# A change to a kernel

A Trainium2 kernel in Tile. Each change is traced through the code before it is run; then its result is given, and at the end why.

## The inputs

From the reference program:

~~~python
D_MODEL = 2048
BATCH = 1
SEQ = 256
DEPTH = 1
CTX_LEN = 256
GRID_W = 64
EPS = 1e-6
MLA_HEADS = 8
MLA_Q_RANK = 512
MLA_KV_RANK = 256
MLA_NOPE = 128
MLA_ROPE = 64
MLA_V = 128
MLA_SCALE = (MLA_NOPE + MLA_ROPE) ** -0.5
ROPE_BASE = 10000.0
Q_BLOCK = 128
DN_HEADS = 8
DN_DK = 128
DN_DV = 128
DN_QKV = DN_HEADS * (2 * DN_DK + DN_DV)
CONV_W = 5
CHUNK = 64
PEER_HEADS = 8
PEER_KEYS = 128
PEER_EXPERTS = PEER_KEYS * PEER_KEYS
PEER_QDIM = 256
PEER_TOPK = 16
PEER_BLOCK = 64
IN_SIZES = (MLA_Q_RANK, MLA_KV_RANK, MLA_ROPE, DN_QKV, DN_HEADS * DN_DV,
            DN_HEADS, DN_HEADS, DN_HEADS, DN_HEADS, D_MODEL, D_MODEL)
D_IN = sum(IN_SIZES)
IN_POINTS = tuple(int(p) for p in np.cumsum(IN_SIZES)[:-1])
kernel_name = 'hybrid_mla_gdn_peer_block'
_drawn_inputs = setup_inputs
def setup_inputs(seed: int = 0) -> dict:
    key = jax.random.key(seed)
    ks = jax.random.split(key, 26)
    f32 = jnp.float32
    L, D = DEPTH, D_MODEL
    def nrm(k, shape, scale=1.0):
        return jax.random.normal(k, shape, f32) * scale
    dt = jnp.exp(jax.random.uniform(ks[14], (L, 2, DN_HEADS), f32, math.log(1e-3), math.log(1e-1)))
    return {
        'x': nrm(ks[0], (BATCH, SEQ, D)),
        'c': nrm(ks[1], (BATCH, D)),
        'ctx': nrm(ks[2], (BATCH, CTX_LEN, D)),
        'c_ctx': nrm(ks[3], (D,)),
        'w_mod': nrm(ks[4], (L, D, 6 * D), 0.5 * D ** -0.5),
        'b_mod': nrm(ks[5], (L, 6 * D), 0.02),
        'norm1_w': 1.0 + nrm(ks[6], (L, D), 0.1),
        'w_in': nrm(ks[7], (L, D, D_IN), D ** -0.5),
        'mla_q_norm_w': 1.0 + nrm(ks[8], (L, MLA_Q_RANK), 0.1),
        'mla_kv_norm_w': 1.0 + nrm(ks[9], (L, MLA_KV_RANK), 0.1),
        'w_uq': nrm(ks[10], (L, MLA_Q_RANK, MLA_HEADS * (MLA_NOPE + MLA_ROPE)), MLA_Q_RANK ** -0.5),
        'w_ukv': nrm(ks[11], (L, MLA_KV_RANK, MLA_HEADS * (MLA_NOPE + MLA_V)), MLA_KV_RANK ** -0.5),
        'dn_conv_w': nrm(ks[12], (L, CONV_W, DN_QKV), CONV_W ** -0.5),
        'dn_a_log': jnp.log(jax.random.uniform(ks[13], (L, 2, DN_HEADS), f32, 1.0, 16.0)),
        'dn_dt_bias': dt + jnp.log(-jnp.expm1(-dt)),
        'dn_norm_w': 1.0 + nrm(ks[15], (L, DN_DV), 0.1),
        'w_branch_a': nrm(ks[16], (L, MLA_HEADS * MLA_V, D), (MLA_HEADS * MLA_V) ** -0.5),
        'w_branch_b': nrm(ks[17], (L, DN_HEADS * DN_DV, D), (DN_HEADS * DN_DV) ** -0.5),
        'w_out': nrm(ks[18], (L, D, D), D ** -0.5),
        'norm2_w': 1.0 + nrm(ks[19], (L, D), 0.1),
        'peer_w_q': nrm(ks[20], (L, D, PEER_HEADS * PEER_QDIM), D ** -0.5),
        'peer_sub_keys': nrm(ks[21], (L, 2, PEER_KEYS, PEER_QDIM // 2), (PEER_QDIM // 2) ** -0.5),
        'peer_u': nrm(ks[22], (L, PEER_EXPERTS, D), D ** -0.5),
        'peer_v': nrm(ks[23], (L, PEER_EXPERTS, D), PEER_HEADS ** -0.5),
        'final_norm_w': 1.0 + nrm(ks[24], (D,), 0.1),
    }
def setup_inputs(seed=0):
    import zlib
    import numpy as np
    out = dict(_drawn_inputs(seed))
    spreads = {}
    factors = {'ctx': 2.772,
     'b_mod': 3.751,
     'norm1_w': 2.863,
     'mla_q_norm_w': 8.0,
     'mla_kv_norm_w': 8.0,
     'w_uq': 3.422,
     'dn_a_log': 2.753,
     'dn_norm_w': 4.518,
     'norm2_w': 6.794,
     'peer_u': 2.672}
    for name, (base, spread) in spreads.items():
        noise = np.random.default_rng([zlib.crc32(name.encode()), seed]).standard_normal(out[name].shape)
        drawn = base * np.exp(spread * noise) if base else spread * noise
        out[name] = __import__('jax').numpy.asarray(drawn.astype(out[name].dtype))
    for name, factor in factors.items():
        out[name] = (out[name] * factor).astype(out[name].dtype)
    return out
~~~

## The kernel

This version passes the check below. Parts that the changes do not touch are left out, as marked.

~~~python
from contextlib import ExitStack
import numpy as np
import concourse.bass as bass
import concourse.tile as tile
from concourse import mybir
from concourse._compat import with_exitstack
F32 = mybir.dt.float32
F32R = mybir.dt.float32r
BF16 = mybir.dt.bfloat16
F16 = mybir.dt.float16
U32 = mybir.dt.uint32
AF = mybir.ActivationFunctionType
OP = mybir.AluOpType
AX = mybir.AxisListType
D = 2048
KB = 16
T = 256
TT = 512
NH = 8
EPS = 1e-6
# ... lines 21 to 27 stand in the diff
K_ID, K_IOTA, K_I16, K_PERSIST = 0, 128, 256, 272
A_PERM, A_DUPI, A_DUPP, A_COS, A_SIN, A_UF, A_UB, A_SEL = 0, 128, 256, 384, 640, 896, 1024, 1152
A_RM, N_CA = 1168, 1168 + 2 * 128
def shape_constants():
    i = np.arange(128)
    ck = np.zeros((128, K_PERSIST), np.float32)
    ck[:, K_ID:K_ID + 128] = np.eye(128)
    ck[:, K_IOTA:K_IOTA + 128] = i[None, :]
    ck[:, K_I16:K_I16 + 16] = np.arange(16)[None, :]
    ca = np.zeros((128, N_CA), np.float32)
    perm = np.zeros((128, 128), np.float32)
# ... lines 39 to 45 left out
    ca[:64, A_DUPI:A_DUPI + 128] = (i[None, :] % 64 == np.arange(64)[:, None])
    ca[:64, A_DUPP:A_DUPP + 128] = np.concatenate([perm[:64, :64]] * 2, axis=1)
    ca[:, A_UF:A_UF + 128] = (i[:, None] <= i[None, :])
    ca[:, A_UB:A_UB + 128] = (i[:, None] >= i[None, :])
    n = np.arange(T)
    inv = (np.float32(10000.0) ** (-np.arange(0, 32, 2, dtype=np.float32) / np.float32(32))).astype(np.float32)
    ang_r = ((n // 64).astype(np.float32)[:, None] * inv).astype(np.float32)
    ang_c = ((n % 64).astype(np.float32)[:, None] * inv).astype(np.float32)
    for p in range(128):
        d = p % 64
        a = (ang_r if d < 32 else ang_c)[:, d % 16]
        ca[p, A_COS:A_COS + T] = np.cos(a)
        ca[p, A_SIN:A_SIN + T] = np.sin(a)
# ... lines 59 to 63 left out
    for d in range(2):
        low = i[None, :] < i[:, None] if d == 0 else i[None, :] > i[:, None]
        ca[:, A_RM + d * 128:A_RM + (d + 1) * 128] = np.where(low, np.float32(NEG), np.float32(0.0))
    return ck, ca
def win_order():
    r = np.arange
    tiles = {"misc": np.concatenate([r(768, 832), r(4928, 4944), np.full(16, -1), r(4944, 4960), np.full(16, -1)])}
# ... lines 71 to 80 left out
        tiles["ga", i] = r(4960 + i * 128, 4960 + (i + 1) * 128)
        tiles["gb", i] = r(7008 + i * 128, 7008 + (i + 1) * 128)
# ... lines 83 to 85 left out
def col_tiles(w, cols):
# ... lines 87 to 91 left out
    return np.ascontiguousarray(g.reshape(k, 128, len(cols), 128).transpose(2, 1, 0, 3))
def layout(x, c, ctx, c_ctx, w_mod, b_mod, norm1_w, w_in, mla_q_norm_w, mla_kv_norm_w, w_uq, w_ukv, dn_conv_w,
           dn_a_log, dn_dt_bias, dn_norm_w, w_branch_a, w_branch_b, w_out, norm2_w, peer_w_q, peer_sub_keys,
           peer_u, peer_v, final_norm_w):
    a = {}
    tok = np.concatenate([ctx[0], x[0]], axis=0)
    a["xT"] = np.ascontiguousarray(tok.reshape(TT, KB, 128).transpose(2, 1, 0))
    cc = np.zeros((128, KB, 32), np.float32)
    cc[:, :, 0] = c[0].reshape(KB, 128).T
    cc[:, :, 1] = c_ctx.reshape(KB, 128).T
    a["cc"] = cc
    a["crow"] = np.ascontiguousarray(c[0].reshape(1, D))
    wm = w_mod[0]
    w1 = wm[:, :2 * D].reshape(KB, 128, 2, D)
    for q, (k0, k1) in enumerate(CHUNKS):
        n = (k1 - k0) * 128
        g = 512 // n
        a["wmod1_%d" % q] = np.ascontiguousarray(
            w1[..., k0 * 128:k1 * 128].reshape(KB // g, g, 128, 2 * n).transpose(0, 2, 1, 3)).reshape(KB // g, 128, 1024)
    a["wmod2"] = np.ascontiguousarray(wm[:, 2 * D:].T.reshape(64, 128, D))
    cols = np.zeros((128, N_COL), np.float32)
    cols[:, C_BMOD:C_BMOD + 96] = b_mod[0].reshape(96, 128).T
    cols[:, C_N1:C_N1 + 16] = norm1_w[0].reshape(16, 128).T
    cols[:, C_N2:C_N2 + 16] = norm2_w[0].reshape(16, 128).T
    cols[:, C_QN:C_QN + 4] = mla_q_norm_w[0].reshape(4, 128).T
    cols[:, C_KVN:C_KVN + 2] = mla_kv_norm_w[0].reshape(2, 128).T
    cols[:, C_CONV:C_CONV + 120] = dn_conv_w[0].reshape(5, 24, 128).transpose(2, 1, 0).reshape(128, 120)
    cols[:, C_DNW] = dn_norm_w[0]
    cols[64:80, C_ALOG] = dn_a_log[0].reshape(16)
    cols[64:80, C_DTB] = dn_dt_bias[0].reshape(16)
    a["cols"] = cols
    a["win"] = col_tiles(w_in[0], list(WIN.values())).reshape(len(WIN), 128, D)
    r = np.arange
    nope = [r(h * 192, h * 192 + 128) for h in range(8)]
    rope = [np.concatenate([r(h * 192 + 128, h * 192 + 192), r(h * 192 + 320, h * 192 + 384)]) for h in range(0, 8, 2)]
    order = nope[:4] + rope[:2] + nope[4:] + rope[2:]
    a["wuq"] = np.ascontiguousarray(
        col_tiles(w_uq[0], order).reshape(6, 2, 128, 4, 128).transpose(0, 2, 1, 3, 4)).reshape(6, 128, 1024)
    a["wukvk"] = np.ascontiguousarray(
        col_tiles(w_ukv[0], [r(h * 256, h * 256 + 128) for h in range(8)]).reshape(2, 4, 128, 2, 128)
        .transpose(0, 2, 1, 3, 4)).reshape(2, 128, 1024)
    vcols = np.concatenate([r(h * 256 + 128, h * 256 + 256) for h in range(8)])
    a["wukvv"] = np.ascontiguousarray(
        np.take(w_ukv[0], vcols, axis=1).reshape(2, 128, 2, 512).transpose(2, 1, 0, 3)).reshape(2, 128, 1024)
    full = [r(i * 128, (i + 1) * 128) for i in range(16)]
    a["wba"] = col_tiles(w_branch_a[0], full).reshape(16, 128, 1024)
    a["wbb"] = col_tiles(w_branch_b[0], full).reshape(16, 128, 1024)
# ... lines 139 to 145 stand in the diff
    return a
@with_exitstack
def tile_block(ctx: ExitStack, tc: tile.TileContext, I, out, dbg=None, upto=99):
    nc = tc.nc
    act, dve, pool, sp = nc.scalar, nc.vector, nc.gpsimd, nc.sync
    keep = {"on": False}
    class pe:
        @staticmethod
        def matmul(*a, **k):
            ins = nc.tensor.matmul(*a, **k)
            return tc.keep_in_program_order(ins) if keep["on"] else ins
        @staticmethod
        def transpose(*a, **k):
            ins = nc.tensor.transpose(*a, **k)
            return tc.keep_in_program_order(ins) if keep["on"] else ins
    L, R = "left", "right"
    dbg = dbg or (lambda name, ap: None)
    def open_pool(name, bufs=1, side=None, space=None):
        st = ExitStack()
        kw = {}
        if side is not None:
            kw["side"] = side
        if space is not None:
            kw["space"] = space
        ctx.callback(st.close)
        return st.enter_context(tc.tile_pool(name=name, bufs=bufs, **kw)), st
    act.preload_act_table_set("natural_log_exp_and_others")
    kp, _ = open_pool("kp", side=L)
    st = {"extra": None}
    st["pool"], st["stack"] = open_pool("stream", side=L)
    dram, _ = open_pool("dram", space=bass.MemoryType.DRAM)
    ps_open = []
    def psum_pool(name):
        if ps_open:
            ps_open.pop()[1].close()
        ps_open.append(open_pool(name, space=bass.MemoryType.PSUM))
    def bank(tag, bufs):
        return ps_open[0][0].tile([128, 512], F32, name="ps_" + tag, tag=tag, bufs=bufs)
    def mm_ps():
        return bank("mm", 2)
    def d_ps():
        return bank("d", 3)
    def r_ps():
        return bank("r", 2)
    def o_ps():
        return bank("o", 1)
    def load_raw(src, n=1024):
        raw = st["pool"].tile([128, 1024], F32, name="raw", bufs=4)
        dst = raw[:, :n]
        if len(src.shape) == 3:
            dst = dst.rearrange("p (a b) -> p a b", a=src.shape[1])
        sp.dma_start(dst, src)
        return raw[:, :n]
    cnt = {"lo": 0}
    def split(raw):
        ne = st["ne"] if st["extra"] is not None else 0
        p, n = (st["extra"], ne) if cnt["lo"] % (4 + ne) >= 4 else (st["pool"], 4)
        hi = p.tile([128, 512], F32R, name="hi", bufs=n)
        lo = p.tile([128, 512], F32R, name="lo", bufs=n)
        act.copy(hi, raw)
        cnt["lo"] += 1
        dve.tensor_tensor(lo, raw, hi.bitcast(F32), op=OP.subtract)
        return hi, lo
    def unit(src):
        raw = load_raw(src)
        return [split(raw[:, i:i + 512]) for i in range(0, raw.shape[-1], 512)]
    def mm3(o, lhs, rhs, start, stop, shared=False):
        lh, ll = lhs
        rh, rl = rhs
        pe.matmul(o, lh, rh, start=start, stop=False, skip_group_check=shared)
        pe.matmul(o, lh, rl, start=False, stop=False, skip_group_check=shared)
        pe.matmul(o, ll, rh, start=False, stop=stop, skip_group_check=shared)
    def blk(u, i):
        hi, lo = u[i // 4]
        i %= 4
        return hi[:, i * 128:(i + 1) * 128], lo[:, i * 128:(i + 1) * 128]
    ident = kp.tile([128, 128], F32, name="ck")
# ... lines 223 to 227 left out
    epsc = kp.tile([128, 1], F32, name="epsc")
    dve.memset(epsc, EPS)
    modc = kp.tile([128, 96], F32, name="modc")
    modx = kp.tile([128, 32], F32, name="modx")
    x1_d = dram.tile([2, 128, D], F32, name="x1_d")
# ... lines 233 to 238 left out
    crow_d = dram.tile([2, 1024], F32, name="crow_d")
    def rstd_of(o, ss, n, tmp, newton):
        act.activation(o, ss, AF.Ln, bias=epsc, scale=1.0 / n)
        act.activation(o, o, AF.Exp, scale=-0.5)
# ... lines 243 to 249 left out
        act.activation(o, o, AF.Exp, scale=-1.0)
        act.activation(o, o, AF.Ln, bias=1.0)
# ... lines 252 to 267 left out
    first = [load_raw(I["wmod1_0"][i]) for i in range(4)]
# ... lines 269 to 279 left out
    tmp0 = p0.tile([128, TT], F32, name="hf", bufs=2)
# ... lines 281 to 300 left out
    def early_load(q):
        k0, k1 = CHUNKS[q]
# ... lines 303 to 313 left out
    def h_part(q, o):
        k0, k1 = CHUNKS[q]
# ... lines 316 to 329 left out
        for k in range(k0, k1):
            hf = p0.tile([128, TT], F32, name="hf", bufs=2)
# ... lines 332 to 336 left out
    def early_mm(q, wq_):
        k0, k1 = CHUNKS[q]
        it = iter(wq_)
        for keys in EARLY:
            if q == 0:
                o = (d_ps, d_ps, d_ps, r_ps, r_ps, o_ps)[EARLY.index(keys)]()
                for i, key in enumerate(keys):
                    early[key] = o[:, i * T:i * T + T] if len(keys) > 1 else o
            for i, key in enumerate(keys):
                n = early[key].shape[-1]
                u = next(it)
                for kk in range(k0, k1):
                    s = slice((kk - k0) * 128, (kk - k0 + 1) * 128)
                    mm3(early[key], (u[0][:, s], u[1][:, s]), (h_hi[:, kk, TT - n:], h_lo[:, kk, TT - n:]),
                        kk == 0 and i == 0, kk == 15 and i == len(keys) - 1, len(keys) > 1)
                    yield
    def silu_row(i):
        x = load_raw(I["crow"][:, i * 1024:(i + 1) * 1024].to_broadcast([128, 1024]))
        t = st["pool"].tile([128, 1024], F32, name="raw", bufs=4)
        sigmoid_of(t, x)
        dve.tensor_tensor(st["crow"], x, t, op=OP.mult)
        pool.dma_start(crow_d[i:i + 1], st["crow"][0:1])
    nq = len(CHUNKS)
    bk = mm_ps()
    x_part(0)
    for _ in mod_mm(0, bk):
        pass
    for q in range(nq):
        nb = mm_ps() if q < nq - 1 else None
        gm = mod_mm(q + 1, nb) if q < nq - 1 else iter(())
        ge = early_mm(q - 1, early_load(q - 1)) if q > 0 else iter(())
        for _ in range(2):
# ... lines 369 to 376 left out
                next(gm, None)
        for g in (gm, ge):
            for _ in g:
                pass
    for _ in early_mm(nq - 1, early_load(nq - 1)):
        pass
    dbg("mod", modc[:, 0:32])
    dbg("h_hi", h_hi.bitcast(F32))
    dbg("h_lo", h_lo.bitcast(F32))
    st_0.close()
# ... lines 387 to 394 stand in the diff
                return
            m, i = mod_todo.pop(0)
            if (m, i) == (0, 1):
                silu_row(1)
            mod_part(m, i, *where)
            if i == 1 and m % 16 == 15:
                mod_sum(m - 15, m + 1)
    def mod_part(m, i, pool_=None):
        if pool_ is None:
            raw = load_raw(I["wmod2"][m, :, i * 1024:(i + 1) * 1024])
        else:
            raw = pool_.tile([128, 1024], F32, name="mraw", bufs=2)
            sp.dma_start(raw, I["wmod2"][m, :, i * 1024:(i + 1) * 1024])
        ins = dve.scalar_tensor_tensor(raw, raw, 1.0, st["crow"], op0=OP.mult, op1=OP.mult,
                                       accum_out=macc[:, m, i:i + 1])
        if pool_ is not None:
            tc.keep_in_program_order(ins)
    def mod_sum(m0, m1):
        mc = modc[:, 32 + m0:32 + m1]
        dve.tensor_tensor(mc, macc[:, m0:m1, 0], macc[:, m0:m1, 1], op=OP.add)
        dve.tensor_tensor(mc, mc, cols[:, C_BMOD + 32 + m0:C_BMOD + 32 + m1], op=OP.add)
    clock = {"t": 0.0}
    chains = []
    def start(g):
        chains.append([clock["t"], g])
    def tick(dt):
        clock["t"] += dt
        for c in list(chains):
            while c in chains and c[0] <= clock["t"] + 1e-6:
# ... lines 424 to 426 left out
                elif d > 0:
                    c[0] = clock["t"] + d
    def win_tile(key, n):
        if key in early:
            return early.pop(key)[:, :n]
        o = mm_ps()
        for i in range(2):
            u = unit(I["win"][WIN_AT[key], :, i * 1024:(i + 1) * 1024])
            mod_unit(MODS[0 if n == TT else 1][i])
            for k in range(8):
                kk = i * 8 + k
                mm3(o[:, :n], blk(u, k), (h_hi[:, kk, TT - n:], h_lo[:, kk, TT - n:]), kk == 0, kk == 15)
# ... lines 439 to 441 left out
    ct, st_ct = open_pool("ct", side=L)
    ckv_hi = ct.tile([128, 2, TT], F32R, name="ckvh")
    ckv_lo = ct.tile([128, 2, TT], F32R, name="ckvl")
    st["crow"] = ct.tile([128, 1024], F32, name="crow")
    dn, st_dn = open_pool("dn", side=L)
    st["extra"], st["ne"] = dn, 1
    silu_row(0)
    ka = dn.tile([128, A_RM - A_UF], F32, name="ka")
    pool.dma_start(ka, I["ca"][:, A_UF:A_RM])
    masks = dn.tile([128, 2, 128], BF16, name="masks")
    o1 = win_tile(("ga", 0), T)
    o2 = win_tile(("gb", 0), T)
    raw = load_raw(I["ca"][:, A_RM:A_RM + 256], 256)
    act.copy(masks, raw.rearrange("p (a b) -> p a b", a=2))
    rc = load_raw(I["ca"][:, A_DUPI:A_UF], A_UF - A_DUPI)
# ... lines 457 to 461 left out
    dve.tensor_copy(identb, ident)
# ... lines 463 to 469 left out
    def preconv(kind, h, n):
# ... lines 471 to 473 left out
        PRE_N.append(h)
        act.copy(pre[:, :s, 2:T + 2], o.rearrange("p (s t) -> p s t", s=s))
        PRE[kind, h] = pre
    def spill(o, dst, sigmoid):
        n = o.shape[-1]
        for i in range(0, n, T):
# ... lines 480 to 482 left out
            else:
                act.copy(g, o[:, i:i + T])
            act.dma_start(dst[..., i:i + T], g)
    fills = [(k, i) for i in range(1, 16) for k in ("ga", "gb")] + [("cq", i) for i in range(4)]
    def fill(n):
        for k, i in fills[:n]:
            if k == "cq":
                spill(win_tile((k, i), T), cq_d[:, i], False)
            else:
                spill(win_tile((k, i), T), gate_d[2 * i + (k == "gb")], True)
# ... lines 493 to 499 stand in the diff
    act.copy(mis[0:64], o[0:64])
    abm = dn.tile([128, TT], F32, name="sgm", bufs=2)
    ab2 = dn.tile([128, TT], F32, name="sgm", bufs=2)
    dtb = cols[64:96, C_DTB:C_DTB + 1]
    nea = dn.tile([128, 1], F32, name="nea")
    act.activation(nea[64:96], cols[64:96, C_ALOG:C_ALOG + 1], AF.Exp)
    dve.tensor_scalar(nea[64:96], nea[64:96], -1.0, None, op0=OP.mult)
    act.activation(abm[64:96], o[64:96], AF.Abs, bias=dtb)
    act.activation(abm[64:96], abm[64:96], AF.Exp, scale=-1.0)
    act.activation(abm[64:96], abm[64:96], AF.Ln, bias=1.0)
    act.activation(ab2[64:96], o[64:96], AF.Relu, bias=dtb)
    dve.tensor_tensor(abm[64:96], abm[64:96], ab2[64:96], op=OP.add)
# ... lines 512 to 514 left out
    for c in range(4):
        pe.transpose(pt[:, c * 64:(c + 1) * 64], abm[64:128, c * 128:(c + 1) * 128], ident[64:128, 64:128])
# ... lines 517 to 525 left out
    act.copy(krs[:, :T], pk[:, :T])
    dve.tensor_tensor(rt, pk2[:, :T], sin, op=OP.mult)
    dve.tensor_tensor(krs[:, T:], pk[:, T:], cos, op=OP.mult)
    dve.tensor_tensor(krs[:, T:], krs[:, T:], rt, op=OP.add)
# ... lines 530 to 535 left out
    sq2 = [dn.tile([128, TT], F32, name="sgm", bufs=2) for _ in range(2)]
    for i in range(2):
        act.activation(sq2[i], ck2[i], AF.Square)
    dve.tensor_tensor(sq2[0], sq2[0], sq2[1], op=OP.add)
# ... lines 540 to 543 left out
    for i in range(2):
        for j in range(2):
            g = dn.tile([128, T], F32, name="gst", bufs=2)
            sl = slice(j * T, (j + 1) * T)
# ... lines 548 to 604 left out
        act.activation(sg, sg, AF.Exp, scale=-0.5)
        dve.scalar_tensor_tensor(o, y, scale, sg, op0=OP.mult, op1=OP.mult)
# ... lines 607 to 609 left out
    def post(kind, h, n):
# ... lines 611 to 619 left out
        if kind == "v":
            pv = d_ps()
# ... lines 622 to 642 left out
    def stage_a(h):
# ... lines 644 to 651 left out
        kk = dn.tile([128, 4, 128], F32, name="kk", bufs=1)
# ... lines 653 to 659 left out
        qe, at, A = {}, {}, {}
# ... lines 661 to 686 left out
            at[d] = dn.tile([128, 2, 128], F32, name="at", bufs=4)
# ... lines 688 to 694 left out
    def solve(h):
        q = dn.tile([128, 32, 32], F32, name="qs", bufs=1)
# ... lines 697 to 699 left out
        for s in range(30, 0, -1):
            w = 31 - s
            tmp = dn.tile([128, 256], F32, name="tq", bufs=1)
# ... lines 703 to 725 left out
    def stage_b(h):
# ... lines 727 to 729 left out
        qe, at, A = H.pop(h)
# ... lines 731 to 742 left out
        X, XT = (xz[:, 0], xz[:, 3]), (xz[:, 2], xz[:, 1])
# ... lines 744 to 773 left out
        first = True
        for i in range(4):
# ... lines 776 to 794 left out
            for d in range(2):
# ... lines 796 to 799 left out
                if c >= 2:
                    osl = po[:, (c - 2) * 128:(c - 1) * 128]
                    qs = slice((c - 2) * 128, (c - 1) * 128)
                    pe.matmul(osl, S[d], qe[d][:, qs], start=first, stop=False, skip_group_check=True)
                    first = False
# ... lines 805 to 814 left out
        on = dn.tile([128, T], F32, name="t2", bufs=2)
# ... lines 816 to 826 left out
        dve.tensor_tensor(on, on, ZS.pop(h), op=OP.mult)
# ... lines 828 to 932 left out
    b1, st_b1 = open_pool("b1", side=L)
# ... lines 934 to 938 left out
    mg = b1.tile([128, KB, T], F32, name="mg")
# ... lines 940 to 956 left out
    def head(hg, kn, vv, qn, qr):
# ... lines 958 to 962 left out
        for t in range(2):
            ts = slice(t * 128, (t + 1) * 128)
# ... lines 965 to 967 left out
            sm = at_.tile([128, 4], F32, name="sm", bufs=3)
            dve.tensor_reduce(sm[:, 0:1], s, axis=AX.X, op=OP.max)
            dve.tensor_scalar(sm[:, 1:2], sm[:, 0:1], -MLA_SCALE, None, op0=OP.mult)
            e = at_.tile([128, TT], F32, name="e", bufs=3)
            act.activation(e, s, AF.Exp, bias=sm[:, 1:2], scale=MLA_SCALE, accum_out=sm[:, 2:3])
            dve.reciprocal(sm[:, 3:4], sm[:, 2:3])
            dve.tensor_scalar(e, e, sm[:, 3:4], None, op0=OP.mult)
            es.append(e)
# ... lines 976 to 979 left out
        for t in range(2):
            ts = slice(t * 128, (t + 1) * 128)
            pp = d_ps()
            for l in range(4):
                pe.transpose(pp[:, l * 128:(l + 1) * 128], es[t][:, l * 128:(l + 1) * 128], ident)
            act.copy(pT[:, :, ts], pp.rearrange("p (l t) -> p l t", l=4))
# ... lines 986 to 992 left out
        act.copy(ya_hi[:, hg], o[:, :T])
        dve.tensor_tensor(ya_lo[:, hg], o[:, :T], ya_hi[:, hg].bitcast(F32), op=OP.subtract)
    keep["on"] = True
    load_yb()
    for g in range(2):
        kn, vv = kv[g]
        qn, qr = att_q(g)
        if g == 0:
            dbg("qn", qn)
            dbg("qr", qr)
            dbg("kn", kn)
            dbg("vv", vv)
        for h in range(4):
            hg = g * 4 + h
            start(head(hg, kn, vv, qn, qr))
            if hg % 2 == 1:
                c4 = slice(hg // 2 * 4, hg // 2 * 4 + 4)
                sp.dma_start(xl[:, c4], I["xT"][:, c4, T:])
            for i in (2 * hg, 2 * hg + 1):
                ob, gb = branch(i, "wbb", yb_hi, yb_lo, 1)
                dve.tensor_tensor(mg[:, i], ob[:, :T], gb, op=OP.mult)
    while chains:
        tick(POLL)
# ... lines 1016 to 1023 stand in the diff
    for i in range(16):
        oa, ga = branch(i, "wba", ya_hi, ya_lo, 0)
        dve.tensor_tensor(ga, oa[:, :T], ga, op=OP.mult)
# ... lines 1027 to 1033 stand in the diff
    for i in range(16):
        o = mm_ps()
        for hf in range(2):
            u = unit(I["wout"][i, :, hf * 1024:(hf + 1) * 1024])
            mod_unit(hf if i < 14 else 2 - hf, b1)
            for k in range(8):
                kk = hf * 8 + k
                mm3(o[:, :T], blk(u, k), (mg_hi[:, kk], mg_lo[:, kk]), kk == 0, kk == 15)
        dve.scalar_tensor_tensor(xl[:, i], o[:, :T], modc[:, 32 + i:33 + i], xl[:, i], op0=OP.mult, op1=OP.add)
        act.activation(mg[:, i], xl[:, i], AF.Copy, scale=wsc[:, i:i + 1])
        sq = b1.tile([128, T], F32, name="sq", bufs=3)
        act.activation(sq, xl[:, i], AF.Square)
        if i == 0:
            ssum = sq
        elif i < 14:
            pool.tensor_tensor(sq, sq, ssum, op=OP.add)
            ssum = sq
        if i >= 13:
            pe.matmul(ssp[:, :T], ones, sq, start=i == 13, stop=i == 15)
    dbg("x1", xl)
    rs = b1.tile([128, T], F32, name="rs")
    tm = b1.tile([128, T], F32, name="tm")
    rstd_of(rs, ssp[:, :T], D, tm, True)
    for k in range(KB):
        (dve, pool)[k % 2].tensor_tensor(mg[:, k], mg[:, k], rs, op=OP.mult)
        act.activation(hx_hi[:, k], mg[:, k], AF.Identity, bias=modc[:, 48 + k:49 + k])
        dve.scalar_tensor_tensor(hx_lo[:, k], mg[:, k], modc[:, 48 + k:49 + k], hx_hi[:, k].bitcast(F32),
                                 op0=OP.add, op1=OP.subtract)
    for t in range(2):
        for i in range(0, 16, 4):
            p = d_ps()
            for j in range(4):
# ... lines 1066 to 1313 stand in the diff
        dve.reciprocal(f[:, 6:7], f[:, 5:6])
        dve.tensor_tensor(f[:, 7:8], f[:, 6:7], f[:, 6:7], op=OP.mult)
        dve.tensor_tensor(f[:, 7:8], f[:, 7:8], f[:, 4:5], op=OP.mult)
# ... lines 1317 to 1331 stand in the diff
    from concourse.bass_utils import run_bass_kernel_spmd
    arrays = layout(**{k: np.asarray(v) for k, v in inputs.items()})
    nc = bacc.Bacc("TRN2", target_bir_lowering=False, num_devices=1)
    ins = {k: nc.dram_tensor("in_" + k, a.shape, mybir.dt.from_np(a.dtype), kind="ExternalInput").ap()
           for k, a in arrays.items()}
    out = nc.dram_tensor("out", (T, D), F32, kind="ExternalOutput").ap()
    with tile.TileContext(nc) as tc:
        tile_block(tc, ins, out)
    r = run_bass_kernel_spmd(nc, [{"in_" + k: a for k, a in arrays.items()}], core_ids=[0])
    return r.results[0]["out"].reshape(1, T, D)
~~~

## The check

Each version is built for the chip and then run in the instruction-level simulator with its race detector on. The run must end, and the outputs must be finite and agree with the reference within bounds. A version can fail by a data race, a semaphore race, a deadlock, NaN or inf, wrong values, a read of memory that it has not written, or a refusal by the build. The simulator fills memory that was never written with NaN and refuses most reads of bytes that still belong to an earlier tile. Tile gives a tile its slot at its first write; tiles of one tag take their slots in the order in which the code first writes them, while other ready work may be reordered; a deadlock over slots is found when the kernel is built.

## Change 1, to the kernel above

~~~diff
--- before.py
+++ after.py
@@ -21,7 +21,6 @@
 MLA_SCALE = 192.0 ** -0.5
 DK_SCALE = 128.0 ** -0.5
 NEG = -1.0e30
-WS = 2.0 ** 15
 CHUNKS = tuple((k, k + 2) for k in range(0, 16, 2))
 C_BMOD, C_N1, C_N2, C_QN, C_KVN, C_CONV, C_DNW, C_ALOG, C_DTB = 0, 96, 112, 128, 132, 134, 254, 255, 256
 N_COL = 257
@@ -139,7 +138,7 @@
     a["wout"] = col_tiles(w_out[0], full).reshape(16, 128, D)
     a["wq"] = col_tiles(peer_w_q[0], full).reshape(16, 128, D)
     a["subk"] = np.ascontiguousarray(peer_sub_keys[0].transpose(2, 0, 1))
-    a["u"] = np.ascontiguousarray(peer_u[0].reshape(128, 128, KB, 128).transpose(1, 3, 2, 0)).reshape(128, 128, D)
+    a["u"] = np.ascontiguousarray(peer_u[0])
     a["v"] = np.ascontiguousarray(peer_v[0])
     a["fnw"] = np.ascontiguousarray(final_norm_w.reshape(1, D))
     a["ck"], a["ca"] = shape_constants()
@@ -387,8 +386,7 @@
     if upto < 1:
         return
     macc = kp.tile([128, 64, 2], F32, name="macc")
-    mod_todo = [(m, 0) for m in range(48)] + [(m, 1) for a in (0, 32, 16) for m in range(a, a + 16)]
-    mod_late = [(m, i) for i in range(2) for m in range(48, 64)]
+    mod_todo = [(m, 0) for m in range(64)] + [(m, 1) for a in (0, 32, 16, 48) for m in range(a, a + 16)]
     def mod_unit(n=1, *where):
         for _ in range(n):
             if not mod_todo:
@@ -493,7 +491,7 @@
         del fills[:n]
     F0, F1, FL = 3, 3, (1, 1, 3, 3, 4, 3, 6, 7)
     D_SOFT, D_PT, D_ROPE = 4.0, 1.5, 0.6
-    HM, ND, NA = 4, 2, 0
+    HM, ND, NA = 3, 2, 1
     POLL, D_STEP, D_CONV, D_SOLVE, D_PLACE = 0.3, 1.5, 11.0, 44.0, 2.5
     o = win_tile("misc", TT)
     mis = dn.tile([128, TT], F32, name="acc", bufs=2)
@@ -1016,8 +1014,8 @@
     keep["on"] = False
     st_at.close()
     hxp, st_hx = open_pool("hxp", side=R)
-    hx_hi = hxp.tile([128, KB, T], F32R, name="hx_hi")
-    hx_lo = hxp.tile([128, KB, T], F32R, name="hx_lo")
+    hx_hi = hxp.tile([128, KB, T], F32R, name="hx_hi", tag="hx", bufs=2)
+    hx_lo = hxp.tile([128, KB, T], F32R, name="hx_lo", tag="hx", bufs=2)
     mgp, st_mg = open_pool("mgp", side=R)
     mg_hi = mgp.tile([128, KB, T], F32R, name="mg_hi")
     mg_lo = mgp.tile([128, KB, T], F32R, name="mg_lo")
@@ -1027,7 +1025,7 @@
         pool.tensor_tensor(ga, ga, mg[:, i], op=OP.add)
         act.copy(mg_hi[:, i], ga)
         dve.tensor_tensor(mg_lo[:, i], ga, mg_hi[:, i].bitcast(F32), op=OP.subtract)
-    mod_unit(len(mod_todo) - 16)
+    mod_unit(len(mod_todo) - 32)
     ssp = o_ps()
     wsc = b1.tile([128, KB], F32, name="wsc")
     dve.scalar_tensor_tensor(wsc, modc[:, 64:80], 1.0, cols[:, C_N2:C_N2 + 16], op0=OP.add, op1=OP.mult)
@@ -1066,248 +1064,154 @@
                 pe.transpose(p[:, j * 128:(j + 1) * 128], xl[:, i + j, t * 128:(t + 1) * 128], ident)
             xs = b1.tile([128, 512], F32, name="xs", bufs=2)
             act.copy(xs, p)
-            pool.dma_start(x1_d[t, :, i * 128:(i + 4) * 128], xs)
+            act.dma_start(x1_d[t, :, i * 128:(i + 4) * 128], xs)
     dbg("hx", hx_hi.bitcast(F32))
     st_mg.close()
+    tk, st_tk = open_pool("tk", side=R)
+    hx = tk.tile([128, KB, T], F32, name="hx")
+    for k in range(KB):
+        act.activation(hx[:, k], mg[:, k], AF.Identity, bias=modc[:, 48 + k:49 + k])
     st_b1.close()
     st_ct.close()
     st["extra"] = None
     if upto < 5:
         return
-    iwt = kp.tile([128, 4, T], F16, name="iwt")
-    actp, st_act = open_pool("actp", side=L)
-    JS = 64
-    iot = actp.tile([128, K_PERSIST - K_IOTA], F32, name="iot")
-    pool.dma_start(iot, I["ck"][:, K_IOTA:])
-    iota, iota16 = iot[:, 0:128], iot[:, K_I16 - K_IOTA:]
-    aa0 = actp.tile([128, JS, T], F32, name="aa0")
-    aa1 = actp.tile([128, 128 - JS, T], F32, name="aa1")
-    def aslot(j, n=1):
-        return aa0[:, j:j + n] if j < JS else aa1[:, j - JS:j - JS + n]
-    def slab(j):
-        return aslot(j)[:, 0]
-    subk = slab(124)
-    pool.dma_start(subk.rearrange("p (a b) -> p a b", a=2), I["subk"])
-    for i in range(0, 16, 2):
-        o = [mm_ps(), mm_ps()]
+    ps_open.pop()[1].close()
+    psa, st_psa = open_pool("psa", space=bass.MemoryType.PSUM)
+    psb, st_psb = open_pool("psb", space=bass.MemoryType.PSUM)
+    def psm(tag):
+        return psb.tile([128, 512], F32, name="ps_" + tag, tag=tag, bufs=2)
+    def hx_tokens(t):
+        o = psa.tile([128, D], F32, name="ps_h", tag="a", bufs=1)
+        for k in range(KB):
+            pe.transpose(o[:, k * 128:(k + 1) * 128], hx[:, k, t * 128:(t + 1) * 128], ident)
+        return o
+    ex, st_ex = open_pool("ex", side=L)
+    subk = ex.tile([128, 2, 128], F32, name="subk")
+    act.dma_start(subk, I["subk"])
+    iota16 = ex.tile([128, 16], F32, name="iota16")
+    act.dma_start(iota16, I["ck"][:, K_I16:K_I16 + 16])
+    sc1 = ex.tile([128, NH, T], F32, name="sc1")
+    g2r = ex.tile([128, D], F32, name="g2r")
+    fs = ex.tile([128, 2, 8], F32, name="fs")
+    per = []
+    for t in range(2):
+        per.append({n: ex.tile([128, 128], dt, name="%s%d" % (n, t)) for n, dt in
+                    (("bs", F32), ("ef", F32), ("ix", U32), ("ixT", U32), ("a", F32))})
+    ROWS = 9
+    def row():
+        return ex.tile([128, D], F32, name="row", bufs=ROWS)
+    def gather(table, ix):
+        r = row()
+        pool.indirect_dma_start(out=r, out_offset=None, in_=I[table],
+                                in_offset=bass.IndirectOffsetOnAxis(ap=ix, axis=0))
+        return r
+    def scores(h, q):
+        p = psm("g")
+        out_ = []
+        for t in range(2):
+            for hf in range(2):
+                pe.matmul(p[:, t * T + hf * 128:t * T + (hf + 1) * 128], q[hf][:, t * 128:(t + 1) * 128],
+                          subk[:, hf], start=True, stop=True)
+            s = ex.tile([128, T], F32, name="s", bufs=2) if t == 0 else sc1[:, h]
+            act.copy(s, p[:, t * T:(t + 1) * T])
+            out_.append(s)
+        return out_
+    def route(t, h, s):
+        bs, ef, ix = per[t]["bs"], per[t]["ef"], per[t]["ix"]
+        hs = slice(h * 16, h * 16 + 16)
+        sml = ex.tile([128, 208], F32, name="sml", bufs=2)
+        top = sml[:, 0:32]
+        idx = sml[:, 32:64].bitcast(U32)
+        idf = sml[:, 64:96]
+        bi = sml[:, 96:112].bitcast(U32)
+        ab = sml[:, 112:144]
+        bi2 = sml[:, 144:176].bitcast(U32)
+        ij = sml[:, 176:208]
         for hf in range(2):
-            for j in range(2):
-                u = unit(I["wq"][i + j, :, hf * 1024:(hf + 1) * 1024])
-                for k in range(8):
-                    kk = hf * 8 + k
-                    mm3(o[j][:, :T], blk(u, k), (hx_hi[:, kk], hx_lo[:, kk]), kk == 0, kk == 15)
-        for j in range(2):
-            act.copy(slab(100 + i + j), o[j][:, :T])
-    psum_pool("ps2")
-    def route_bufs(t):
-        big, ij = slab(116 + 2 * t), slab(117 + 2 * t)
-        return big, ij, big[:, 0:128]
-    def route(t, h):
-        ts = slice(t * 128, (t + 1) * 128)
-        big, ij, bs = route_bufs(t)
-        if True:
-            s0 = 84 + 8 * (h % 2)
-            p = bank("g", 2)
-            for hf in range(2):
-                pe.matmul(p[:, hf * 128:(hf + 1) * 128], slab(100 + 2 * h + hf)[:, ts],
-                          subk[:, hf * 128:(hf + 1) * 128], start=True, stop=True)
-            s = slab(s0)
-            act.copy(s, p[:, :T])
-            sml = slab(s0 + 1)
-            top = sml[:, 0:32]
-            idx = sml[:, 32:64].bitcast(U32)
-            idf = sml[:, 64:96]
-            bi = sml[:, 96:112].bitcast(U32)
-            ab = sml[:, 112:144]
-            for hf in range(2):
-                sv = s[:, hf * 128:(hf + 1) * 128]
-                m0, m1 = top[:, hf * 16:hf * 16 + 8], top[:, hf * 16 + 8:hf * 16 + 16]
-                dve.max(out=m0, in_=sv)
-                dve.max_index(out=idx[:, hf * 16:hf * 16 + 8], in_max=m0, in_values=sv)
-                dve.match_replace(out=sv, in_to_replace=m0, in_values=sv, imm_value=-3.0e38)
-                dve.max(out=m1, in_=sv)
-                dve.max_index(out=idx[:, hf * 16 + 8:hf * 16 + 16], in_max=m1, in_values=sv)
-            dve.tensor_copy(idf, idx)
-            cand = slab(s0 + 2).rearrange("p (a b) -> p a b", a=16)
-            dve.tensor_tensor(cand, top[:, 0:16][:, :, None].to_broadcast([128, 16, 16]),
-                              top[:, 16:32][:, None, :].to_broadcast([128, 16, 16]), op=OP.add)
-            cf = slab(s0 + 2)
-            b0, b1_ = bs[:, h * 16:h * 16 + 8], bs[:, h * 16 + 8:h * 16 + 16]
-            dve.max(out=b0, in_=cf)
-            dve.max_index(out=bi[:, 0:8], in_max=b0, in_values=cf)
-            dve.match_replace(out=cf, in_to_replace=b0, in_values=cf, imm_value=-3.0e38)
-            dve.max(out=b1_, in_=cf)
-            dve.max_index(out=bi[:, 8:16], in_max=b1_, in_values=cf)
-            bi2 = sml[:, 144:176].bitcast(U32)
-            dve.tensor_scalar(bi2[:, 0:16], bi, 4, None, op0=OP.logical_shift_right)
-            dve.tensor_scalar(bi2[:, 16:32], bi, 15, None, op0=OP.bitwise_and)
-            dve.tensor_copy(ab, bi2)
-            for hf in range(2):
-                eq = slab(s0 + 3 + hf).rearrange("p (a b) -> p a b", a=16)
-                dve.tensor_tensor(eq, ab[:, hf * 16:hf * 16 + 16][:, :, None].to_broadcast([128, 16, 16]),
-                                  iota16[:, None, :].to_broadcast([128, 16, 16]), op=OP.is_equal)
-                dve.tensor_tensor(eq, eq, idf[:, hf * 16:hf * 16 + 16][:, None, :].to_broadcast([128, 16, 16]),
-                                  op=OP.mult)
-                dve.tensor_reduce(ij[:, hf * 128 + h * 16:hf * 128 + h * 16 + 16], eq, axis=AX.X, op=OP.add)
+            sv = s[:, hf * 128:(hf + 1) * 128]
+            m0, m1 = top[:, hf * 16:hf * 16 + 8], top[:, hf * 16 + 8:hf * 16 + 16]
+            dve.max(out=m0, in_=sv)
+            dve.max_index(out=idx[:, hf * 16:hf * 16 + 8], in_max=m0, in_values=sv)
+            dve.match_replace(out=sv, in_to_replace=m0, in_values=sv, imm_value=-3.0e38)
+            dve.max(out=m1, in_=sv)
+            dve.max_index(out=idx[:, hf * 16 + 8:hf * 16 + 16], in_max=m1, in_values=sv)
+        dve.tensor_copy(idf, idx)
+        cf = ex.tile([128, T], F32, name="cf", bufs=2)
+        dve.tensor_tensor(cf.rearrange("p (a b) -> p a b", a=16), top[:, 0:16][:, :, None].to_broadcast([128, 16, 16]),
+                          top[:, 16:32][:, None, :].to_broadcast([128, 16, 16]), op=OP.add)
+        b0, b1_ = bs[:, h * 16:h * 16 + 8], bs[:, h * 16 + 8:h * 16 + 16]
+        dve.max(out=b0, in_=cf)
+        dve.max_index(out=bi[:, 0:8], in_max=b0, in_values=cf)
+        dve.match_replace(out=cf, in_to_replace=b0, in_values=cf, imm_value=-3.0e38)
+        dve.max(out=b1_, in_=cf)
+        dve.max_index(out=bi[:, 8:16], in_max=b1_, in_values=cf)
+        dve.tensor_scalar(bi2[:, 0:16], bi, 4, None, op0=OP.logical_shift_right)
+        dve.tensor_scalar(bi2[:, 16:32], bi, 15, None, op0=OP.bitwise_and)
+        dve.tensor_copy(ab, bi2)
+        eq = ex.tile([128, 512], F32, name="eq", bufs=2)
+        eq3 = eq.rearrange("p (a b) -> p a b", a=32)
+        dve.tensor_tensor(eq3, ab[:, :, None].to_broadcast([128, 32, 16]),
+                          iota16[:, None, :].to_broadcast([128, 32, 16]), op=OP.is_equal)
+        eq4 = eq.rearrange("p (f a b) -> p f a b", f=2, a=16)
+        dve.tensor_tensor(eq4, eq4, idf.rearrange("p (f b) -> p f b", f=2)[:, :, None, :].to_broadcast([128, 2, 16, 16]),
+                          op=OP.mult)
+        dve.tensor_reduce(ij, eq3, axis=AX.X, op=OP.add)
+        dve.scalar_tensor_tensor(ef[:, hs], ij[:, 0:16], 128.0, ij[:, 16:32], op0=OP.mult, op1=OP.add)
+        dve.tensor_copy(ix[:, hs], ef[:, hs])
+    def by_choice(out, src):
+        tp = ex.tile([128, 128], F32, name="tp", bufs=2)
+        dve.transpose(tp, src)
+        for a in range(4):
+            for b in range(4):
+                act.copy(out(b, a), tp[32 * a:32 * a + 32, 32 * b:32 * b + 32])
     def route_end(t):
-        ts = slice(t * 128, (t + 1) * 128)
-        big, ij, bs = route_bufs(t)
+        bs = per[t]["bs"]
         b3 = bs.rearrange("p (h k) -> p h k", h=8)
         dve.tensor_tensor(b3[:, :, 1:16], b3[:, :, 1:16], b3[:, :, 0:1].to_broadcast([128, 8, 15]), op=OP.subtract)
         dve.tensor_tensor(b3[:, :, 0:1], b3[:, :, 0:1], b3[:, :, 0:1], op=OP.subtract)
         act.activation(bs, bs, AF.Exp)
-        sm = big[:, 128:136]
+        sm = fs[:, t]
         dve.tensor_reduce(sm, b3, axis=AX.X, op=OP.add)
-        dve.reciprocal(big[:, 136:144], sm)
-        dve.tensor_tensor(b3, b3, big[:, 136:144][:, :, None].to_broadcast([128, 8, 16]), op=OP.mult)
-        p = bank("g", 2)
-        for i, a in enumerate((ij[:, 0:128], ij[:, 128:256], bs)):
-            pe.transpose(p[:, i * 128:(i + 1) * 128], a, ident)
-        r1 = slab(84)[:, 0:128]
-        q3 = p[:, :384].rearrange("p (a t) -> p a t", a=3)
-        act.copy(iwt[:, 0:2, ts], q3[:, 0:2])
-        act.activation(iwt[:, 2, ts], q3[:, 2], AF.Copy, scale=WS)
-        dve.scalar_tensor_tensor(r1, q3[:, 2], WS, iwt[:, 2, ts], op0=OP.mult, op1=OP.subtract)
-        act.copy(iwt[:, 3, ts], r1)
-    u_units = []
-    def u_load(j):
-        if j < 128:
-            for hf in range(2):
-                u_units.append(unit(I["u"][j, :, hf * 1024:(hf + 1) * 1024]))
-    def u_tile(j, o):
-        u_load(j + 1)
-        for hf in range(2):
-            u = u_units.pop(0)
-            for k in range(8):
-                kk = hf * 8 + k
-                mm3(o, blk(u, k), (hx_hi[:, kk], hx_lo[:, kk]), kk == 0, kk == 15)
-    gq, st_gq = open_pool("gq", side=L)
-    def grid(g, t):
-        tile_, j0 = (aa0, 0) if g == 0 else (aa1, JS)
-        pv = bank("g", 2).rearrange("p (t j) -> p t j", t=8)
-        a = gq.tile([128, 128, 8], F16, name="ga", bufs=2)
-        b = gq.tile([128, JS, 8], F16, name="gb", bufs=1)
-        bw = gq.tile([128, 2, JS, 8], F16, name="gbw", bufs=2)
-        for o, c, n in ((a, 0, 128), (b, 1, JS)):
-            k0 = j0 if c else 0
-            dve.tensor_tensor(o.rearrange("p n (a b) -> p n a b", a=2),
-                              iota4[:, k0:k0 + n][:, :, None].to_broadcast([128, n, 2, 4]),
-                              iwt[:, c, t:t + 8].rearrange("p (a b) -> p a b", a=2)[:, None].to_broadcast([128, n, 2, 4]),
-                              op=OP.is_equal)
-        dve.tensor_tensor(bw, b[:, None].to_broadcast([128, 2, JS, 8]),
-                          iwt[:, 2:4, t:t + 8][:, :, None, :].to_broadcast([128, 2, JS, 8]), op=OP.mult)
-        for i in range(8):
-            for w in range(2):
-                pe.matmul(pv[:, i], a[:, :, i], bw[:, w, :, i], start=w == 0, stop=w == 1)
-        av = tile_[:, :, t:t + 8].rearrange("p j t -> p t j")
-        dve.tensor_tensor(av, av, pv, op=OP.mult)
-    iota4 = gq.tile([128, 128, 4], F16, name="iota4")
-    dve.tensor_copy(iota4, iota[:, :, None].to_broadcast([128, 128, 4]))
-    u_load(0)
-    todo = [(route, (t, h)) for t in range(2) for h in range(8)]
-    todo.insert(8, (route_end, (0,)))
-    todo.append((route_end, (1,)))
-    todo1 = [(grid, (0, t)) for t in range(0, T, 8)]
-    for j in range(0, 128, 2):
-        o = bank("y", 6)
-        for i in range(2):
-            u_tile(j + i, o[:, i * T:(i + 1) * T])
-        act.activation(aslot(j, 2), o.rearrange("p (a t) -> p a t", a=2), AF.Gelu)
-        if todo and j % 4 == 0:
-            f, a = todo.pop(0)
-            f(*a)
-        if j >= JS - 2:
-            for _ in range(-(-len(todo1) * 2 // (128 - j))):
-                f, a = todo1.pop(0)
-                f(*a)
-    dbg("iw", iwt)
-    st_hx.close()
-    gp, st_g = open_pool("gp", side=R)
-    vv_ = I["v"].rearrange("(i j) d -> i j d", j=128)
-    y = [[None] * 4 for _ in range(2)]
-    todo1 = [(grid, (1, t)) for t in range(0, T, 8)]
-    lt, st_lt = open_pool("lt", side=R)
-    fs = gp.tile([128, 2, 8], F32, name="fs")
-    def wsplit(j):
-        wh = gp.tile([128, T], F32R, name="wh", bufs=4)
-        wl = gp.tile([128, T], F32R, name="wl", bufs=4)
-        act.copy(wh, slab(j))
-        dve.tensor_tensor(wl, slab(j), wh.bitcast(F32), op=OP.subtract)
-        return wh, wl
-    def vmm(j, w, u, c, ts_=(0, 1)):
-        for t in ts_:
-            ts = slice(t * 128, (t + 1) * 128)
-            if j == 0:
-                y[t][c] = bank("y", 6) if c < 3 else bank("g", 2)
-            mm3(y[t][c], (w[0][:, ts], w[1][:, ts]), u, j == 0, j == 127)
-    def fnw_load(c):
-        return load_raw(I["fnw"][:, c * 512:(c + 1) * 512].to_broadcast([128, 512]), 512)
-    def out_chunk(t, c, fw):
-        cs = slice(c * 512, (c + 1) * 512)
-        tmp = gx.tile([128, 512], F32, name="ft", bufs=2)
-        dve.tensor_tensor(tmp, y[t][c], g2r[:, cs], op=OP.mult)
-        dve.tensor_tensor(x1[:, t, cs], x1[:, t, cs], tmp, op=OP.add)
-        act.activation(tmp, x1[:, t, cs], AF.Square, accum_out=fs[:, t, c:c + 1])
-        (pool if c < 3 else dve).tensor_tensor(x1[:, t, cs], x1[:, t, cs], fw, op=OP.mult)
-    v_units = {}
-    def v_load(j):
-        if j < 128:
-            w = wsplit(j)
-            u = unit(vv_[:, j, 0:1024])
-            if j % 2 == 0:
-                v_units["c2"] = load_raw(vv_[:, j:j + 2, 1024:1536])
-            u.append(split(v_units["c2"][:, 512 * (j % 2):512 * (j % 2) + 512]))
-            v_units[j] = w, u
-    v_load(0)
-    for j in range(128):
-        w, u = v_units.pop(j)
-        v_load(j + 1)
-        for c in range(3):
-            vmm(j, w, u[c], c)
-        if j < JS - 6:
-            for _ in range(-(-len(todo1) // (JS - 6 - j))):
-                f, a = todo1.pop(0)
-                f(*a)
-        elif j < 124 and mod_late and j % 3 != 2:
-            m, i = mod_late.pop(0)
-            if m == 48:
-                st["crow"] = lt.tile([128, 1024], F32, name="crow")
-                sp.dma_start(st["crow"], crow_d[i:i + 1].to_broadcast([128, 1024]))
-            mod_part(m, i, lt)
-            if not mod_late:
-                mod_sum(48, 64)
-    st_gq.close()
-    st_lt.close()
-    gx, st_gx = open_pool("gx", side=R)
-    g2r = gx.tile([128, D], F32, name="g2r")
-    x1 = gx.tile([128, 2, D], F32, name="x1")
-    act.activation(fs[:, 0, 5:6], epsc, AF.Sqrt)
-    for t in range(2):
-        sp.dma_start(x1[:, t], x1_d[t])
-    for i in range(0, 16, 4):
-        p = bank("g", 2)
-        for j in range(4):
-            pe.transpose(p[:, j * 128:(j + 1) * 128], modc[:, 80 + i + j:81 + i + j].to_broadcast([128, 128]), ident)
-        act.activation(g2r[:, i * 128:(i + 4) * 128], p, AF.Copy, scale=1.0 / WS)
-    last = []
-    for j in range(0, 128, 2):
-        u = unit(vv_[:, j:j + 2, 1536:2048])
-        for i in range(2):
-            last.append((j + i, wsplit(j + i), u[i]))
-        if j < 124 or j == 126:
-            for t in range(2):
-                for l in last:
-                    vmm(*l, 3, (t,))
-            last = []
-        if j in (8, 16, 24):
-            fw = fnw_load(j // 8 - 1)
-            for t in range(2):
-                out_chunk(t, j // 8 - 1, fw)
-        if j == 120:
-            fw = fnw_load(3)
-    for t in range(2):
-        out_chunk(t, 3, fw)
+        dve.reciprocal(sm, sm)
+        dve.tensor_tensor(b3, b3, sm[:, :, None].to_broadcast([128, 8, 16]), op=OP.mult)
+        ixT = per[t]["ixT"]
+        by_choice(lambda r, c: ixT[32 * r:32 * r + 32, 32 * c:32 * c + 32], per[t]["ef"])
+    def first(t, c, h_):
+        r = gather("u", per[t]["ix"][:, c:c + 1])
+        dve.scalar_tensor_tensor(r, r, 1.0, h_, op0=OP.mult, op1=OP.mult, accum_out=per[t]["a"][:, c:c + 1])
+    ZW = {}
+    def weigh(t):
+        a, bs = per[t]["a"], per[t]["bs"]
+        act.activation(a, a, AF.Gelu)
+        dve.tensor_tensor(a, a, bs, op=OP.mult)
+        zw = ZW[t]
+        by_choice(lambda r, c: zw[32 * r:32 * r + 32, c, 0::33], a)
+    def zw_tile(t):
+        z = hxp.tile([128, 4, 1024], F32, name="zw%d" % t, tag="hx", bufs=2)
+        dve.memset(z, 0.0)
+        ZW[t] = z
+    def second(t, b, y):
+        zw = ZW[t]
+        rows = [gather("v", per[t]["ixT"][:, 32 * g + b:32 * g + b + 1]) for g in range(4)]
+        for c in range(4):
+            cs = slice(c * 512, (c + 1) * 512)
+            for g in range(4):
+                pe.matmul(y[32 * g:32 * g + 32, cs], zw[:, g, 32 * b:32 * b + 32], rows[g][:, cs],
+                          start=b == 0, stop=b == 31)
+    def finish(t, y):
+        x = row()
+        sp.dma_start(x, x1_d[t])
+        fw = row()
+        sp.dma_start(fw, I["fnw"].to_broadcast([128, D]))
         f = fs[:, t]
+        for c in range(4):
+            cs = slice(c * 512, (c + 1) * 512)
+            tmp = ex.tile([128, 512], F32, name="eq", bufs=2)
+            dve.tensor_tensor(tmp, y[:, cs], g2r[:, cs], op=OP.mult)
+            dve.tensor_tensor(x[:, cs], x[:, cs], tmp, op=OP.add)
+            act.activation(tmp, x[:, cs], AF.Square, accum_out=f[:, c:c + 1])
+            dve.tensor_tensor(x[:, cs], x[:, cs], fw[:, cs], op=OP.mult)
         dve.tensor_reduce(f[:, 4:5], f[:, 0:4], axis=AX.X, op=OP.add)
         dve.tensor_scalar(f[:, 4:5], f[:, 4:5], 1.0 / D, EPS, op0=OP.mult, op1=OP.add)
         act.activation(f[:, 5:6], f[:, 4:5], AF.Sqrt)
@@ -1317,15 +1221,68 @@
         dve.tensor_scalar(f[:, 7:8], f[:, 7:8], -0.5, 1.5, op0=OP.mult, op1=OP.add)
         dve.tensor_tensor(f[:, 6:7], f[:, 6:7], f[:, 7:8], op=OP.mult)
         for c in range(2):
-            xs = x1[:, t, c * 1024:(c + 1) * 1024]
+            xs = x[:, c * 1024:(c + 1) * 1024]
             if c == 0:
                 act.activation(xs, xs, AF.Copy, scale=f[:, 6:7])
             else:
                 dve.tensor_scalar(xs, xs, f[:, 6:7], None, op0=OP.mult)
             sp.dma_start(out[t * 128:(t + 1) * 128, c * 1024:(c + 1) * 1024], xs)
-    st_gx.close()
-    st_g.close()
-    st_act.close()
+    h_ = hx_tokens(0)
+    s1 = []
+    for h in range(NH):
+        qs = []
+        for j in range(2):
+            o = psm("mm")
+            for hf in range(2):
+                u = unit(I["wq"][2 * h + j, :, hf * 1024:(hf + 1) * 1024])
+                for k in range(8):
+                    kk = hf * 8 + k
+                    mm3(o[:, :T], blk(u, k), (hx_hi[:, kk], hx_lo[:, kk]), kk == 0, kk == 15)
+            q = ex.tile([128, T], F32, name="q", bufs=4)
+            act.copy(q, o[:, :T])
+            qs.append(q)
+        s0, s = scores(h, qs)
+        s1.append(s)
+        route(0, h, s0)
+        if h > 0:
+            for c in range(h * 16 - 16, h * 16):
+                first(0, c, h_)
+    mod_unit(len(mod_todo))
+    for i in range(0, 16, 4):
+        p = psm("g")
+        for j in range(4):
+            pe.transpose(p[:, j * 128:(j + 1) * 128], modc[:, 80 + i + j:81 + i + j].to_broadcast([128, 128]), ident)
+        act.copy(g2r[:, i * 128:(i + 4) * 128], p)
+    route_end(0)
+    zw_tile(0)
+    zw_tile(1)
+    for c in range(112, 128):
+        first(0, c, h_)
+    weigh(0)
+    st_psb.close()
+    h_ = hx_tokens(1)
+    route(1, 0, s1[0])
+    psy, st_psy = open_pool("psy", space=bass.MemoryType.PSUM)
+    y = psy.tile([128, D], F32, name="ps_y", tag="y", bufs=1)
+    for b in range(32):
+        if b % 4 == 2 and b < 30:
+            route(1, b // 4 + 1, s1[b // 4 + 1])
+        second(0, b, y)
+        for c in range(4 * b, 4 * b + 4):
+            first(1, c, h_)
+    route_end(1)
+    weigh(1)
+    y1 = psa.tile([128, D], F32, name="ps_h", tag="a", bufs=1)
+    for b in range(32):
+        second(1, b, y1)
+        if b == 2:
+            finish(0, y)
+    finish(1, y1)
+    st_psy.close()
+    st_psa.close()
+    st_ex.close()
+    st_tk.close()
+    st_hx.close()
     st["stack"].close()
 def kernel(**inputs):
     import concourse.bacc as bacc
~~~

### Trace

1. Hunks in order.
 - `WS` goes.
 - `a["u"]` becomes plain rows [16384, 2048].
 - `mod_todo` grows from 96 to 128 entries; `mod_late` goes.
 - `HM, NA` become 3 and 1.
 - `hx_hi`/`hx_lo` share tag `hx`, bufs 2.
 - `mod_unit(len(mod_todo) - 32)` replaces -16.
 - The x1_d store moves to the act queue.
 - New pools: `tk` (hx), `psa`, `psb`, `ex`, later `psy`.
 - Routing now yields expert indices; u and v rows are gathered; the v product uses diagonal weights `zw`.
 - The tail drives it all; `mod_unit(len(mod_todo))` runs inside it.

2. Does `WS` survive anywhere? The old uses were the weight split and the `1.0 / WS` in g2r. Both are gone; g2r is now a plain `act.copy(g2r[...], p)` and the weights `bs` are unscaled. This closes.

3. Does the row index match? `ef = ij[0:16]*128 + ij[16:32]`, at most 127*128+127 = 16383, exact in fp32. The table has 16384 rows of 2048 F32. `ix` is U32, written by `dve.tensor_copy(ix[:, hs], ef[:, hs])` in `route(0, h, s0)`. `first(0, c, h_)` runs over c = 16(h-1)..16h-1, so head 0 is gathered after its route, and c = 112..127 after the loop. For t=1, `route(1, b//4+1)` runs at b = 2, 6, ..., 26, and b = 4 first needs c = 16, head 1, routed at b = 2. At b = 28 head 7 is needed, routed at b = 26. The order holds.

4. Is `by_choice` a true transpose? `dve.transpose` works in 32x32 blocks (the Trainium skill, VectorE page). Block (a,b) transposed goes to `out(b, a)`, so partitions are choices 32b.. and columns are tokens 32a... For zw, `0::33` of 1024 gives 0, 33, ..., 1023, which is 32 elements. In `zw[:, g, 32*b:32*b+32]` the only nonzero column is 33b - 32b = b, hence token 32g+b, and the gathered rows use `ixT[:, 32*g+b]`. At b = 0, 15 and 31 the columns are 0, 15 and 31. The mapping is right.

5. PSUM: psa is [128, 2048] F32 = 8 KiB = four banks; psb has tags mm and g, two banks each. Total eight. `st_psb.close()` precedes psy's four banks. In `second`, do the `start=b == 0` matmuls of four quadrants clear one another? The PSUM page gives the zero region as bank x written quadrants; output partitions 32g..32g+31 touch one quadrant each. Every b then adds to all 32 rows of the quadrant, with zeros except at row b. The four `c` slices are separate banks. No interference.

6. Tag `hx`: hi and lo take two 16 KiB slots (16*256*4). zw0 and zw1 have 4*1024*4 = 16 KiB. Their memsets come in code after the last `mm3` on hx_hi/hx_lo, and `hx_tokens(1)` reads the separate tile `hx` in tk. The memset covers every byte before the diagonal writes. Closed.

7. Rows: nine slots. `second` holds four, `first` uses one at a time, `finish` holds x and fw. `finish(0, y)` needs y, which is already complete, so those two slots come free. Tag `a`: h_(0), h_(1), y1 each follow the earlier one's last reader. `first` has one PSUM input and one SBUF input, which the PSUM page allows to VectorE. No cycle here.

8. Space: ex is about 72 + 8 + 8 + 5 KiB for rows, sc1, g2r and per, plus some 15 KiB of small tiles; hxp 32, tk 16, stream 32. That is under 195 KiB and well inside 208.

9. mod_todo: 64 entries with i=0, then 64 with i=1 in the order 0, 32, 16, 48. `mod_unit(len(mod_todo) - 32)` leaves m = 16..31 and 48..63 if at least 32 remain. The wout loop pops `hf if i < 14 else 2 - hf`: 14 for i = 0..13, then 3 + 3 = 6, so 20. That finishes 16..31 (with 32 left, the 16th at i=14, hf=0), before `modc[:, 48+k]` is read. With 32 left there, twelve entries, m = 52..63, remain. MODS and other pops are in lines left out; fewer than 21 entries at that point would leave none, but the printed -32 reckons with 32.

10. What do the remaining entries read? `mod_unit(len(mod_todo))` calls `mod_part(m, 1)`, which multiplies by `st["crow"]`. That name was bound in `st["crow"] = ct.tile([128, 1024], ...)`, and the printed tail has `st_ct.close()` before `ex` is opened on the same side. The removed code reloaded it: `st["crow"] = lt.tile(...)` with a DMA from `crow_d`. The new tail has no reload, and no printed line reads `crow_d` now. So a tile of a closed pool is read.

11. What happens to its bytes? ct holds ckv_hi 4 KiB, ckv_lo 4 KiB, crow 4 KiB: crow is near 8..12 KiB. With ex laid where ct was, subk takes 1 KiB, iota16 a little, and sc1 8 KiB, so sc1 and g2r cover crow's range. A tile's release depends on all its accessors. sc1 therefore waits for the late `mod_part` instructions.

12. Can these run first? Each needs a `raw` slot, and raw tiles are first written in code order, behind all 64 `load_raw` calls of the wq loop. Those units feed `mm3` into psm("mm") with two banks, freed by `act.copy(q, ...)`; q has four slots, freed by `scores`, whose `act.copy(s, ...)` for t=1 writes sc1. So sc1 waits on crow's release, crow on the late raw tiles, these on the wq stream, and the wq stream on sc1. It stops after a few heads. Were the release instead fixed at the pool's close, the late reads would meet sc1's and g2r's bytes.

13. Weighing: the gather, the diagonal product and the PSUM reuse close. The remaining fault is the use of `st["crow"]` after `st_ct.close()`. It depends on entries left over, which the unprinted MODS decides, and on the builder's treatment of a closed pool's tile. The forecast is a slot cycle found at the build, with a read of another tile's bytes as the next likeliest form.

Verdict before the run: it deadlocks (chance of passing: 30 in 100).

### Result

The version deadlocked.

~~~text
DeadlockException: Deadlock detected!
Tile zw0_15391 (needed by I-15392, InstMemset from kernel.py::1192) is waiting for a slot of tag 'hx' of pool 'hxp' (bufs=2); all of that tag's slots are held by hx_hi_11193, hx_lo_11194.
Tile ps_mm_13520 (needed by I-13531, InstMatmult from kernel.py::154) is waiting for a slot of tag 'mm' of pool 'psb' (bufs=2); all of that tag's slots are held by ps_mm_13342, ps_mm_13413.
Tile ps_h_15496 (needed by I-15497, InstMatmult from kernel.py::158) is waiting for a slot of tag 'a' of pool 'psa' (bufs=1); all of that tag's slots are held by ps_h_13325.
Tile hi_13594 (needed by I-13596, InstTensorCopy from kernel.py::204) is waiting for a slot of tag 'hi' (without tag= or offset=, a tile's tag is its name) of pool 'stream' (bufs=4); all of that tag's slots are held by hi_13523, hi_13527, hi_13557, hi_13561.
Tile raw_13850 (needed by I-13851, InstDMACopy from kernel.py::196) is waiting for a slot of tag 'raw' (without tag= or offset=, a tile's tag is its name) of pool 'stream' (bufs=4); all of that tag's slots are held by raw_13592, raw_13626, raw_13779, raw_13813.
If the tiles on a line above must be live at the same time, raise bufs= for their tag or give some of them another tag.
  line 1295, in kernel: with tile.TileContext(nc) as tc:
~~~

## Trying a fix

Step 12 found the cycle through `crow`. Here `ps_mm_13342` and `ps_mm_13413`, head 0's banks, already stay held, so `ps_mm_13520` waits, as do `hi_13594` and `raw_13850`. The late `mod_unit` must run before `st_ct.close()`.

~~~diff
--- before.py
+++ after.py
@@ -1072,4 +1072,5 @@
     for k in range(KB):
         act.activation(hx[:, k], mg[:, k], AF.Identity, bias=modc[:, 48 + k:49 + k])
+    mod_unit(len(mod_todo))
     st_b1.close()
     st_ct.close()
@@ -1248,5 +1249,4 @@
             for c in range(h * 16 - 16, h * 16):
                 first(0, c, h_)
-    mod_unit(len(mod_todo))
     for i in range(0, 16, 4):
         p = psm("g")
~~~

The remaining `mod_part` calls then take their `raw` slots before the wq stream, so the release of `crow` no longer depends on that stream. No tile or byte is added, and `modc` is complete before `g2r` reads it. The risk is a second fault hidden behind this one, in the gathers, the `row` slots or the quadrant accumulation, or another tile that holds back the copies into `q`. Chance of passing: 77 in 100.

The patched version passed the check.

The run confirms that finishing the remaining entries before `st_ct.close()` removes the deadlock; it was not run on a chip. It does not show which `ex` tile lay over crow's bytes. The patch cures the fault: it puts the last `raw` tiles of those entries ahead of the wq stream, and every read of crow ahead of the pool's close. "must run before `st_ct.close()`" is too strong: a reload of crow into an open pool would also serve.

## Why change 1 failed

The deciding rule is Tile's documented release step with its default for pools: a tile is released only after all its accessors, and every tile of a later pool on a released pool's bytes waits for all of that pool's users. Before the change, at most 16 entries stood ahead of the wout loop, which pops up to 20, so none outlived `ct`. The `mod_late` entries read a crow reloaded from `crow_d` into `lt`, which was still open.

On a chip. The build stops while the instructions are being ordered, so no program exists and nothing reaches a chip.

The trace in hindsight. The forecast was right, and steps 10 to 12 decided it. Step 12 is false twice. "behind all 64 `load_raw` calls of the wq loop": 8 × 2 × 2 units with one load each make 32. "It stops after a few heads": the held pair of `mm` banks is head 0's, because `ps_mm_13342` directly follows `ps_h_13325` and its sixteen transposes, and head 1's first tile waits.

Step 11's choice of sc1 and g2r as the tiles over crow was a guess at placement; the held banks point to an earlier block, likely at `q`. Step 9's count of 12 leans on left-out MODS lines; the patch does not depend on it, since `mod_unit(len(mod_todo))` takes every entry that is left. The first result settles step 12's alternative: a cycle, not a read of foreign bytes.

To carry over. When a change moves leftover work past a pool's close, count the entries that remain and check every tile they read against that close, then ask whether their own slots queue behind work that needs the closed pool's space.
